# A change to a kernel

A Trainium2 kernel in Tile. Each change is traced through the code before it is run; then its result is given, and at the end why.

## The inputs

From the reference program:

~~~python
D_MODEL = 1024
BATCH = 1
SEQ = 256
DEPTH = 2
HG_HEADS = 4
HG_DK = 128
HG_DV = 128
HG_K = HG_HEADS * HG_DK
HG_V = HG_HEADS * HG_DV
HG_CHUNK = 64
SG_GROUPS = 4
SG_WIDTH = 512
SG_GROUP_DIM = SG_WIDTH // SG_GROUPS
SG_CHUNK = 128
D_FF = 2816
ALPHA = (2 * DEPTH) ** 0.25
BETA = (8 * DEPTH) ** -0.25
LN_EPS = 1e-5
RMS_EPS = 1e-6
D_IN = 2 * HG_K + 2 * HG_V + 2 * SG_WIDTH + 2 * D_MODEL
IN_SPLITS = (HG_K,
             2 * HG_K,
             2 * HG_K + HG_V,
             2 * HG_K + 2 * HG_V,
             2 * HG_K + 2 * HG_V + SG_WIDTH,
             2 * HG_K + 2 * HG_V + 2 * SG_WIDTH,
             2 * HG_K + 2 * HG_V + 2 * SG_WIDTH + D_MODEL)
D_MIX = D_MODEL
ATT_HEAD_DIM = 64
ATT_WIDTH = D_MIX // 2
ATT_HEADS = ATT_WIDTH // ATT_HEAD_DIM
DILATED_GROUPS = ((128, 1), (512, 4), (2048, 16))
ROPE_THETA = 500000.0
ROPE_DIM = ATT_HEAD_DIM // 4
MLSTM_WIDTH = D_MIX - ATT_WIDTH
MLSTM_HEADS = 4
MLSTM_HEAD_DIM = MLSTM_WIDTH // MLSTM_HEADS
def setup_inputs(seed=0):
    out = dict(first_inputs(seed))
    for name, value in second_inputs(seed + 1).items():
        if name != "x":
            out[name + "_2"] = value
    return out
def setup_inputs(seed=0):
    import zlib
    import numpy as np
    out = dict(_drawn_inputs(seed))
    spreads = {}
    factors = {'hg_norm_g': 22.792,
     'sg_ln_g': 31.261,
     'sg_ln_b': 30.067,
     'sg_bs': 3.69,
     'conv_b_2': 7.493}
    for name, (base, spread) in spreads.items():
        noise = np.random.default_rng([zlib.crc32(name.encode()), seed]).standard_normal(out[name].shape)
        drawn = base * np.exp(spread * noise) if base else spread * noise
        out[name] = __import__('jax').numpy.asarray(drawn.astype(out[name].dtype))
    for name, factor in factors.items():
        out[name] = (out[name] * factor).astype(out[name].dtype)
    return out
~~~

## The kernel

This version passes the check below. Parts that the changes do not touch are left out, as marked.

~~~python
import heapq
import math
from contextlib import ExitStack
import numpy as np
import concourse.bass as bass
import concourse.tile as tile
from concourse import mybir
from concourse._compat import with_exitstack
F32 = mybir.dt.float32
F32R = mybir.dt.float32r
U8 = mybir.dt.uint8
AF = mybir.ActivationFunctionType
ALU = mybir.AluOpType
AX = mybir.AxisListType
PSUM = bass.MemoryType.PSUM
P = 128
D = 1024
S = 256
FF = 2816
NG = FF // 256
ALPHA = 4.0**0.25
LN_EPS = 1e-5
RMS_EPS = 1e-6
BIG = 1e30
# ... lines 25 to 37 stand in the diff
    0, 128, 256, 768, 784, 800, 928, 1056, 1184,
)
def hs(h):
    return slice(h * P, (h + 1) * P)
class Core:
    def __init__(self, ctx, tc, a, out, order):
        self.tc, self.nc, self.a, self.out = tc, tc.nc, a, out
        self.order = order
# ... lines 46 to 57 stand in the diff
            for kind, n in (("ffn", 66), ("mixer1", 56) if what == "b1" else ("mixer2", 36), ("ffn", 66)):
                self.phase += [(kind, m) for m in range(n)]
        self.next_dma = self.next_split = 0
        self.stages, self.units = {}, {}
        self.n = 0
        self.clock = 0
        self.queue = []
        self.pos = [0, 0]
        self.x = [None, None]
        self.sh = {}
    def nm(self, s):
        self.n += 1
        return f"{s}_{self.n}"
# ... lines 71 to 77 stand in the diff
        heapq.heappush(self.queue, (self.clock + n, self.nm("later"), fn))
    def start(self, g):
        done = {"done": False}
        def go():
            n = next(g, None)
            if n is None:
                done["done"] = True
            else:
                self.later(n, go)
        go()
        return done
    def due(self):
        while self.queue and self.queue[0][0] <= self.clock:
            heapq.heappop(self.queue)[2]()
# ... lines 92 to 97 stand in the diff
            if n == "end":
                live[i] = False
            elif n is None:
                self.clock += 1
                self.due()
            else:
                free[i] = self.clock + n
# ... lines 105 to 111 stand in the diff
            else:
                i = None
# ... lines 114 to 126 stand in the diff
        while self.next_dma <= min(v, self.nunit - 1):
            t = self.stg.tile([P, 1024], F32, tag="stg", name=self.nm("stg"))
            self.nc.sync.dma_start(t, self.a["ws"][self.next_dma])
            self.stages[self.next_dma] = t
            self.next_dma += 1
    def split(self, u):
        while self.next_split <= min(u, self.nunit - 1):
            v = self.next_split
            self.fetch(v)
            w = self.stages.pop(v)
# ... lines 137 to 145 stand in the diff
                    self.nc.vector.tensor_sub(wl[h], half, wh[h])
            self.units[v] = (wh, wl)
            self.next_split += 1
            self.fetch(v + STAGES)
# ... lines 150 to 156 stand in the diff
    def to_T(self, src, name="xT"):
        tp = self.transposed(src)
        hi = self.slot((P, 512), F32R, name + "h")
        lo = self.slot((P, 512), F32R, name + "l")
        self.nc.scalar.activation(hi, tp, AF.Copy)
        self.nc.vector.tensor_sub(lo, tp, hi)
        return hi, lo
    def mm3(self, accs, xh, xl, wh, wl, start, stop):
# ... lines 165 to 178 stand in the diff
            if u == 3:
                fn(acc)
            yield
    def rows(self, i, ks, xT, accs, first, last):
        late = []
        for k in ks:
            wh, wl = self.units[self.pos[i]]
            xh, xl = xT(k)
            both = k <= last - TAIL
            cs = (0, 1) if both else (0,)
            self.mm3([accs[c] for c in cs], xh, xl, [wh[c] for c in cs], [wl[c] for c in cs],
                     k == first, k == last)
            if not both:
                late.append((xh, xl, wh, wl, k))
            if k == last:
                for xh, xl, wh, wl, k in late:
                    self.mm3([accs[1]], xh, xl, [wh[1]], [wl[1]], k == first, k == last)
            self.pos[i] += 1
            yield
    def part(self, *xT):
        def f(k):
            hi, lo = xT[k // 4]
            return hi[:, hs(k % 4)], lo[:, hs(k % 4)]
        return f
# ... lines 203 to 208 left out
        self.sh[key] = [self.row(src[512 * h:512 * h + 512]) for h in range(n)]
    def prepare(self, i, n, *what):
        if i == 0:
            for key, src in what:
                self.later(n, lambda key=key, src=src: self.prefetch(key, src))
    def rows_of(self, i, key):
        return self.sh[key] if i == 0 else self.sh.pop(key)
    def rsqrt(self, out, v, eps):
# ... lines 217 to 250 stand in the diff
            nc.vector.scalar_tensor_tensor(t[h], self.x[i][h], ALPHA, accs[h], op0=ALU.mult, op1=ALU.add)
            nc.vector.bn_stats(st[:, 6 * h:6 * h + 6], t[h])
        mv = self.small(2)
# ... lines 254 to 277 stand in the diff
    def gains(self, i, post, pre):
        pool = self.nc.gpsimd
        gp = self.rows_of(i, ("r",) + pre)
        xg = self.sh["xg", i] = [self.slot(name="xg") for _ in range(2)]
        if i == 0:
            self.sh["gg"] = [self.slot(name="gg") for _ in range(2)]
        for h in range(2):
# ... lines 285 to 325 stand in the diff
        xg = [self.slot(name="xg") for _ in range(2)]
# ... lines 327 to 336 stand in the diff
                if 0 <= t - s < n:
                    stages[s](t - s)
            yield step
# ... lines 340 to 346 stand in the diff
    def hgrn(self, i, l, z, res):
        nc = self.nc
        q, k, f, b, A = (self.slot(name=n) for n in ("q", "k", "f", "b", "A"))
        tp = self.transposed(z["zq"])
        nc.scalar.activation(q, tp, AF.Copy)
        yield 2
        tp = self.transposed(z["zf"])
        nc.scalar.activation(f, tp, AF.Sigmoid)
        nc.scalar.activation(k, tp, AF.Sigmoid, scale=-1.0)
# ... lines 356 to 368 left out
        ps = self.sm()
# ... lines 370 to 431 left out
        ss = self.small(4)
        junk = self.slot(name="junk")
# ... lines 434 to 439 left out
        rs = self.small(4)
# ... lines 441 to 459 left out
    def sgu(self, i, l, z, res):
# ... lines 461 to 466 left out
        gv = z["gv"]
        st = self.small(6)
        nc.vector.bn_stats(st, gv)
        mv = self.small(2)
        nc.vector.bn_aggr(mv, st)
        rs = self.small(1)
# ... lines 473 to 476 left out
        nc.vector.scalar_tensor_tensor(v, gv, rs, bb, op0=ALU.mult, op1=ALU.add)
        yield 2
        ps = self.sm()
# ... lines 480 to 482 left out
        for h in range(4):
            nc.vector.scalar_tensor_tensor(ub[:, hs(h)], ps[:, hs(h)],
                                           self.prm[:, PRM_BS + 4 * l + h:PRM_BS + 4 * l + h + 1],
# ... lines 486 to 492 stand in the diff
            def f(acc):
                z[name] = self.slot(name=name)
                nc.scalar.activation(z[name], acc, AF.Copy)
            return f
        def gelu(name, scale):
# ... lines 498 to 504 left out
                def tanh():
                    nc.scalar.activation(t, t, AF.Tanh, scale=math.sqrt(2 / math.pi) / scale)
# ... lines 507 to 522 left out
        def tanh(name):
            def f(acc):
                z[name] = self.slot(name=name)
                nc.scalar.activation(z[name], acc, AF.Tanh, scale=0.5)
            return f
        def branch(name, T, y):
            while T not in res:
                yield 1
            accs = self.accs()
            yield from self.rows(i, range(4), self.part(res[T]), accs, 0, 3)
            for h in range(2):
                t = self.slot(name="y")
                nc.vector.scalar_tensor_tensor(t, z[f"{name}{h}"], 1.0, accs[h], op0=ALU.add, op1=ALU.mult)
                if len(y) < 2:
                    y.append(t)
                else:
# ... lines 539 to 556 stand in the diff
        yield TURN
# ... lines 558 to 564 stand in the diff
        nc.vector.tensor_scalar_mul(hrs, rs, 0.5)
        def to_cv(name):
            def f(acc):
                if i == 0:
                    J[name] = [self.slot((P, 2, S), name="cv") for _ in range(2)]
                t = self.slot(name=name)
                nc.scalar.activation(t, acc, AF.Identity, scale=rs)
                def turn():
                    tp = self.transposed(t)
                    for n, cv in enumerate(J[name]):
                        nc.vector.tensor_copy(cv[:, :, P * i:P * i + P],
                                              tp[:, 256 * n:256 * n + 256].rearrange("p (k t) -> p k t", k=2))
                    if i == 1:
                        self.start(self.conv(l, J, name))
                self.later(2, turn)
            return f
        def gates(k):
# ... lines 582 to 591 stand in the diff
            nc.vector.scalar_tensor_tensor(gt, ps[:, 0:16], rs, self.gb[:, 16 * l:16 * l + 16],
                                           op0=ALU.mult, op1=ALU.add)
            if i == 1:
                self.later(2, lambda: self.start(self.gates(l, J)))
        def mv(acc):
# ... lines 597 to 616 left out
                def turn():
                    tp = self.transposed(t)
                    o = self.slot(name=name + "T")
                    nc.scalar.activation(o, tp, AF.Copy, scale=scale)
                    J[name, i] = o
# ... lines 622 to 628 left out
        def mo(acc):
            g, = self.rows_of(i, ("mg", l))
            t = self.slot(name="mo")
            nc.scalar.activation(t, acc, AF.Tanh, scale=hrs)
            def last():
# ... lines 634 to 654 stand in the diff
    def gates(self, l, J):
        nc = self.nc
        ig = self.slot((4, 2, S), name="gi")
        f = self.slot((4, 2, S), name="gf")
        for i in range(2):
            ps = self.sm()
# ... lines 661 to 668 left out
        nc.scalar.activation(e, e, AF.Exp, scale=-1.0)
# ... lines 670 to 673 left out
        G = self.slot((4, 2, S), name="gG")
        g = self.slot((4, 2, S), name="gg")
        turn = (lambda t: t[:, 0, :]), (lambda t: t[:, 1, ::-1])
# ... lines 677 to 684 left out
        ps = self.sm()
        for j in range(2):
            for d in range(2):
                for n, t in enumerate((g, c)):
                    o = ((n * 2 + j) * 2 + d) * 4
                    nc.tensor.transpose(ps[:, o:o + 4], t[:, d, hs(j)], self.ident[0:4, 0:4])
# ... lines 691 to 701 stand in the diff
            bia = self.prm[:, PRM_CB + 8 * l + kk:PRM_CB + 8 * l + kk + 1]
            eng.tensor_scalar(t, src, w(2), bia, op0=ALU.mult, op1=ALU.add)
            u = self.slot((P, S), name="cu") if eng is nc.gpsimd else None
            for j in (0, 1, 3, 4):
                to = slice(max(0, 2 - j), S - max(0, j - 2))
                at = slice(max(0, j - 2), S - max(0, 2 - j))
                if u is None:
                    eng.scalar_tensor_tensor(t[:, to], src[:, at], w(j), t[:, to], op0=ALU.mult, op1=ALU.add)
# ... lines 710 to 719 stand in the diff
            nc.scalar.activation(th, t, AF.Tanh, scale=0.5)
            ths.append(th)
# ... lines 722 to 726 left out
        if name == "mk":
            while ("vx", 1) not in J or "G" not in J:
                yield 1
            self.start(self.mlstm(l, J))
# ... lines 731 to 739 stand in the diff
                st = self.sm()
                for j in range(2):
                    nc.tensor.matmul(st[:, j * S:(j + 1) * S], pq["mk"][h][:, hs(j)], pq["mq"][h],
                                     start=True, stop=True)
# ... lines 744 to 751 stand in the diff
            nc.vector.tensor_tensor(W[n][:, 0:2, :], g2, tri.unsqueeze(1).to_broadcast([P, 2, P]), op=ALU.add)
# ... lines 753 to 764 left out
        def out(n):
# ... lines 766 to 779 left out
            for j in range(2):
                c = cell[j][:, hs(h)]
                if d == 0:
                    nc.vector.tensor_scalar(c, nd[:, j, 0:P], rec[:, j:j + 1], None, op0=ALU.mult)
# ... lines 784 to 809 stand in the diff
            J["cellT", i] = self.to_T(cell[i], "mT")
            yield 1
    def attention(self, l, J):
# ... lines 813 to 822 left out
                    nc.tensor.matmul(ps[:, hh * S + j * P:hh * S + j * P + P], J["aq", i][r, hs(head // 2)],
                                     J["ak", j][r, hs(head // 2)], start=True, stop=True)
# ... lines 825 to 835 left out
        def turn(n):
            lg, mx, sums = T[n]
            tp = self.transposed(lg.rearrange("p a s -> p (a s)"))
            pT = self.slot(name="pT")
            nc.scalar.activation(pT, tp, AF.Copy)
            nc.vector.reciprocal(sums, sums)
            T[n] = (pT, sums)
        def out(n):
# ... lines 844 to 853 left out
            if n % 4 == 3:
                def last():
                    J["attnT", i] = self.to_T(at[i], "mT")
                self.later(2, last)
# ... lines 858 to 869 stand in the diff
                nc.sync.dma_start(self.x[i][h], a["x"][i * P:(i + 1) * P, 512 * h:512 * h + 512])
        self.later(16, load_x)
        if i == 0:
            self.later(24, self.setup)
        ln = lambda l, n: ((("g", l, n), a["ln_g"][l, n]), (("b", l, n), a["ln_b"][l, n]))
        gain = lambda l, n: (("r", l, n), a["norm_gain_2"][l, n])
        order = list(self.order)
# ... lines 877 to 923 stand in the diff
        nc, a, cp = self.nc, self.a, self.cp
# ... lines 925 to 932 left out
    def bounds(self):
        nc, cp = self.nc, self.cp
# ... lines 935 to 943 left out
            nc.vector.tensor_mul(e[:, 4 * n:4 * n + 4], e[:, 4 * n:4 * n + 4], s)
# ... lines 945 to 950 stand in the diff
        nc, a, cp = self.nc, self.a, self.cp
        self.accs_live = 0
        self.nhalf = cp.tile([P, 4], F32, name="nhalf")
        self.mask = cp.tile([P, len(LEVELS) * 64], U8, name="mask")
# ... lines 955 to 964 stand in the diff
        def load(i, h):
            nc.sync.dma_start(self.xT0[i][h].rearrange("p (k t) -> p k t", k=4),
                              a["xT"][:, 4 * h:4 * h + 4, i * P:(i + 1) * P])
        nc.gpsimd.memset(self.nhalf, -0.5)
        load(0, 0)
# ... lines 970 to 984 stand in the diff
    return w.reshape(4, 2, P, c, 512).transpose(3, 0, 2, 1, 4).reshape(4 * c, P, 1024)
# ... lines 986 to 995 stand in the diff
    for what, l in order:
        if what == "b1":
# ... lines 998 to 1004 left out
            parts += _ffn(v["ffn2_w13"][l], v["ffn2_w2"][l])
        else:
# ... lines 1007 to 1013 stand in the diff
    c = np.zeros((P, C_N), np.float32)
    r = np.arange(P)
# ... lines 1016 to 1041 left out
    con, mask = _constants()
# ... lines 1043 to 1055 left out
def _build(inputs, order=_ORDER):
# ... lines 1057 to 1072 left out
~~~

## The check

Each version is built for the chip and then run in the instruction-level simulator with its race detector on. The run must end, and the outputs must be finite and agree with the reference within bounds. A version can fail by a data race, a semaphore race, a deadlock, NaN or inf, wrong values, a read of memory that it has not written, or a refusal by the build. The simulator fills memory that was never written with NaN and refuses most reads of bytes that still belong to an earlier tile. Tile gives a tile its slot at its first write; tiles of one tag take their slots in the order in which the code first writes them, while other ready work may be reordered; a deadlock over slots is found when the kernel is built.

## Change 1, to the kernel above

~~~diff
--- before.py
+++ after.py
@@ -25,13 +25,23 @@
 LEVELS = (64, 32, 16, 8, 4, 2, 1)
 LAG = 6
 LEAD = 2
+MORE = 3
+FIRST = 3
+RAMP = 3
+STEP = 1
 TAIL = 2
 LAGS = dict(ffn=9, mixer1=6, mixer2=6)
-STAGES = 3
-SLOTS = 90
-HG, AT, ML, CV = 3, 2, 2, 2
+STAGES = 4
+SLOTS = 31
+RING = 12
+HG = 3
+AT = 1
+ML = 2
+CV = 3
+CP = 2
 NORM = 5
 TURN = 1
+OWN = 2
 BLOCKS = ((0, 4), (4, 8), (8, 11))
 PRM_BS, PRM_LB, PRM_CW, PRM_CB, PRM_N = 0, 8, 16, 96, 112
 C_ID, C_ONE, C_LC, C_COS, C_SIN, C_TF, C_TB, C_TL, C_N = (
@@ -46,12 +56,12 @@
         p = lambda n, b, **k: ctx.enter_context(tc.tile_pool(name=n, bufs=b, **k))
         self.cp = p("cp", 1)
         self.stg = p("stg", STAGES)
+        self.whp = p("whp", 4 * RING)
         self.sp = p("sp", SLOTS)
         self.vp = p("vp", 2)
-        self.st = p("st", 8)
+        self.st = p("st", 12)
         self.big = p("big", 4, space=PSUM)
-        self.grp = p("grp", 2, space=PSUM)
-        self.tpp = p("tpp", 2, space=PSUM)
+        self.grp = p("grp", 4, space=PSUM)
         self.nunit = a["ws"].shape[0]
         self.phase = []
         for what, _ in order:
@@ -71,7 +81,9 @@
     def slot(self, shape=(P, 512), dt=F32, name="s"):
         return self.sp.tile(list(shape), dt, tag="s", name=self.nm(name))
     def small(self, cols, name="m"):
-        return self.st.tile([P, cols], F32, tag=f"m{cols}", name=self.nm(name))
+        return self.st.tile([P, cols], F32, tag=f"m{cols}", name=self.nm(name), bufs=12 if cols < 4 else 8)
+    def pin(self, ins):
+        return self.tc.keep_in_program_order(ins)
     def bank(self, pool, tag, shape=(P, 512)):
         return pool.tile(list(shape), F32, tag=tag, name=self.nm(tag))
     def later(self, n, fn):
@@ -92,6 +104,15 @@
     def run_all(self):
         gens = [self.tokens(0), self.tokens(1)]
         live, free = [True, True], [0, 0]
+        def part(i, h):
+            hi, lo = (t[:, i, 512 * h:512 * h + 512] for t in (self.xh, self.xl))
+            self.pin(self.nc.scalar.activation(hi, self.xT0[i][h], AF.Copy))
+            self.pin(self.nc.vector.tensor_sub(lo, self.xT0[i][h], hi))
+        for h in range(2):
+            part(0, h)
+            self.split(h)
+        for h in range(2):
+            part(1, h)
         self.split(LEAD)
         def step(i):
             n = next(gens[i], "end")
@@ -105,7 +126,7 @@
         while any(live):
             ready = [live[i] and free[i] <= self.clock for i in range(2)]
             lag = self.pos[0] - self.pos[1]
-            if ready[1] and (lag >= min(LAG, self.max_lag()) or not ready[0]):
+            if ready[1] and (lag >= min(LAG, self.max_lag(), 1 + self.pos[0] // 4) or not ready[0]):
                 i = 1
             elif ready[0] and lag <= self.max_lag():
                 i = 0
@@ -114,13 +135,18 @@
                 self.clock += 1
                 self.due()
             if i is not None:
-                self.split(max(self.pos[0] + LEAD, self.pos[i] + 1))
+                self.split(self.pos[i] + 1)
+                self.split(min(self.pos[0] + self.lead(), self.next_split + STEP - 1))
                 step(i)
             for u in [u for u in self.units if u < min(self.pos)]:
                 del self.units[u]
         while self.queue:
             self.clock += 1
             self.due()
+    def lead(self):
+        kind, n = self.phase[min(self.pos[0], self.nunit - 1)]
+        left = dict(ffn=66, mixer1=56, mixer2=36)[kind] - n
+        return LEAD + (MORE if n < FIRST else max(0, MORE - left // RAMP))
     def max_lag(self):
         return LAGS[self.phase[min(self.pos[0], self.nunit - 1)][0]]
     def fetch(self, v):
@@ -137,9 +163,11 @@
             wh, wl = [], []
             for h in range(2):
                 half = w[:, h * 512:h * 512 + 512]
-                wh.append(self.slot((P, 512), F32R, "wh"))
-                wl.append(self.slot((P, 512), F32R, "wl"))
-                self.nc.scalar.activation(wh[h], half, AF.Copy)
+                wh.append(self.whp.tile([P, 512], F32R, tag="w", name=self.nm("wh")))
+                wl.append(self.whp.tile([P, 512], F32R, tag="w", name=self.nm("wl")))
+                r = self.nc.scalar.activation(wh[h], half, AF.Copy)
+                if v < 3:
+                    self.pin(r)
                 if h and self.pool_share(*self.phase[v]):
                     self.nc.gpsimd.tensor_tensor(wl[h], half, wh[h], op=ALU.subtract)
                 else:
@@ -150,7 +178,7 @@
     def pool_share(self, kind, n):
         return kind == "mixer2" and 8 <= n < 28 and n % 3 == 2
     def transposed(self, src, n=4):
-        tp = self.bank(self.tpp, "tp")
+        tp = self.bank(self.grp, "g")
         for j in range(n):
             self.nc.tensor.transpose(tp[:, hs(j)], src[:, hs(j)], self.ident)
         return tp
@@ -165,14 +193,19 @@
         for q, (a, b) in enumerate(((xh, wh), (xh, wl), (xl, wh))):
             for c in range(len(accs)):
                 self.nc.tensor.matmul(accs[c], a, b[c], start=start and q == 0, stop=stop and q == 2)
-    def group(self, i, xT, fn, extra=None):
-        acc = self.bank(self.grp, "grp")
+    def to_x(self, i, srcs):
+        for h, src in enumerate(srcs):
+            tp = self.transposed(src)
+            hi, lo = (t[:, i, 512 * h:512 * h + 512] for t in (self.xh, self.xl))
+            self.nc.scalar.activation(hi, tp, AF.Copy)
+            self.nc.vector.tensor_sub(lo, tp, hi)
+    def group(self, i, fn, extra=None):
+        acc = self.bank(self.grp, "g")
         for u in range(4):
             wh, wl = self.units[self.pos[i]]
             for j in range(2):
                 k = 2 * u + j
-                hi, lo = xT[k // 4]
-                self.mm3([acc], hi[:, hs(k % 4)], lo[:, hs(k % 4)], [wh[j]], [wl[j]], k == 0, k == 7)
+                self.mm3([acc], self.xh[:, i, hs(k)], self.xl[:, i, hs(k)], [wh[j]], [wl[j]], k == 0, k == 7)
                 if extra:
                     extra(k)
             self.pos[i] += 1
@@ -217,34 +250,104 @@
         n = v.shape[1]
         self.nc.vector.tensor_scalar_add(out, v, eps)
         self.nc.gpsimd.tensor_tensor(out, out, self.nhalf[:, 0:n], op=ALU.pow)
-    def ffn(self, i, xT, rs):
-        nc = self.nc
-        accs = self.accs()
-        for g0, g1 in BLOCKS:
-            hT = {}
-            def hidden(acc, g):
-                sg = self.slot(name="sg")
-                nc.scalar.activation(sg[:, 0:256], acc[:, 0:256], AF.Silu, scale=1.0 if rs is None else rs)
-                nc.vector.scalar_tensor_tensor(sg[:, 256:512], acc[:, 256:512], 0.5 if rs is None else rs,
-                                               sg[:, 0:256], op0=ALU.mult, op1=ALU.mult)
-                def turn():
-                    tp = self.transposed(sg[:, 256:512], 2)
-                    t = self.slot((P, 512), F32R, "hT")
-                    nc.scalar.activation(t[:, 0:256], tp[:, 0:256], AF.Copy)
-                    nc.vector.tensor_sub(t[:, 256:512], tp[:, 0:256], t[:, 0:256])
-                    hT[g] = t
-                self.later(2, turn)
-            for g in range(g0, g1):
-                yield from self.group(i, xT, lambda acc: hidden(acc, g))
-            def part(k):
-                t, j = hT[k // 2], k % 2
-                return t[:, hs(j)], t[:, hs(2 + j)]
-            yield from self.rows(i, range(2 * g0, 2 * g1), part, accs, 0, 2 * NG - 1)
+    def ffn(self, i, rs):
+        nc = self.nc
+        J = self.sh["ffn"] = {} if i == 0 else self.sh["ffn"]
+        accs = J["accs", i] = self.accs()
+        def hidden(acc, g):
+            sg = self.slot(name="sg")
+            nc.scalar.activation(sg[:, 0:256], acc[:, 0:256], AF.Silu, scale=1.0 if rs is None else rs)
+            if rs is None:
+                nc.vector.scalar_tensor_tensor(sg[:, 256:512], acc[:, 256:512], 0.5, sg[:, 0:256],
+                                               op0=ALU.mult, op1=ALU.mult)
+            else:
+                nc.vector.tensor_mul(sg[:, 256:512], acc[:, 256:512], sg[:, 0:256])
+            def turn():
+                tp = self.transposed(sg[:, 256:512], 2)
+                t = self.slot((P, 512), F32R, "hT")
+                nc.scalar.activation(t[:, 0:256], tp[:, 0:256], AF.Copy)
+                nc.vector.tensor_sub(t[:, 256:512], tp[:, 0:256], t[:, 0:256])
+                for c in range(2):
+                    J["h", i, 2 * g + c] = t[:, hs(c)], t[:, hs(2 + c)]
+            self.later(2, turn)
+        for g in range(OWN):
+            yield from self.group(i, lambda acc: hidden(acc, g))
+        if i == 1:
+            yield from self.joint(J, rs)
+        while "done" not in J:
+            yield 1
+        g0, g1 = BLOCKS[-1]
+        yield from self.rows(i, range(2 * g0, 2 * g1), lambda k: J["h", i, k], accs, 0, 2 * NG - 1)
         return accs
-    def ln_residual(self, i, accs, l, n):
+    def joint(self, J, rs):
+        nc = self.nc
+        for n, (g0, g1) in enumerate(BLOCKS):
+            for g in range(max(g0, OWN), g1):
+                acc = [self.bank(self.grp, "g") for _ in range(2)]
+                for u in range(4):
+                    p, c = divmod(u, 2)
+                    wh, wl = self.units[self.pos[1]]
+                    out = acc[p][:, 256 * c:256 * c + 256].rearrange("p (i t) -> p i t", i=2)
+                    for k in range(8):
+                        for q, (w, x) in enumerate(((wh, self.xh), (wl, self.xh), (wh, self.xl))):
+                            nc.tensor.matmul(out, w[k // 4][:, hs(k % 4)], x[:, :, hs(k)],
+                                             start=k + q == 0, stop=k == 7 and q == 2)
+                    self.both(1)
+                    if u == 3:
+                        self.gate(J, acc, g, rs)
+                    yield
+            if n == len(BLOCKS) - 1:
+                break
+            for k in range(2 * g0, 2 * g1):
+                wh, wl = self.units[self.pos[1]]
+                for i in range(2):
+                    xh, xl = J["h", i, k]
+                    self.mm3(J["accs", i], xh, xl, wh, wl, k == 0, False)
+                self.both(1)
+                yield
+        J["done"] = True
+    def both(self, n):
+        for i in range(2):
+            self.pos[i] += n
+        self.clock += n
+    def gate(self, J, acc, g, rs):
+        nc = self.nc
+        sg = self.slot(name="sg")
+        if rs is None:
+            nc.scalar.activation(sg, acc[0], AF.Silu)
+            nc.vector.scalar_tensor_tensor(sg, acc[1], 0.5, sg, op0=ALU.mult, op1=ALU.mult)
+        else:
+            v = lambda t: t.rearrange("p (c t) -> p c t", c=2)
+            nc.vector.tensor_tensor(v(sg), v(acc[0]), self.rsb.unsqueeze(1).to_broadcast([P, 2, S]), op=ALU.mult)
+            nc.scalar.activation(sg, sg, AF.Silu)
+            nc.vector.tensor_mul(sg, acc[1], sg)
+        hi, lo = self.slot((P, 512), F32R, "hTh"), self.slot((P, 512), F32R, "hTl")
+        nc.scalar.activation(hi, sg, AF.Copy)
+        nc.vector.tensor_sub(lo, sg, hi)
+        for i in range(2):
+            for c in range(2):
+                o = slice(256 * c + 128 * i, 256 * c + 128 * i + 128)
+                J["h", i, 2 * g + c] = hi[:, o], lo[:, o]
+    def spread(self, i, rs):
+        nc = self.nc
+        t = self.slot((P, P), name="dg")
+        nc.vector.tensor_scalar(t, self.ident, rs, None, op0=ALU.mult)
+        ps = self.bank(self.grp, "g")
+        nc.tensor.matmul(ps[:, 0:P], self.ones, t, start=True, stop=True)
+        nc.scalar.activation(self.rsb[:, hs(i)], ps[:, 0:P], AF.Copy)
+    def pre_gains(self, i, ln, pre):
+        gp = self.rows_of(i, ("r",) + pre)
+        if i == 0:
+            for n in "gb":
+                t = self.sh[n + "r"] = [self.slot(name=n + "r") for _ in range(2)]
+                for h in range(2):
+                    self.nc.gpsimd.tensor_tensor(t[h], self.sh[(n,) + ln][h], gp[h], op=ALU.mult)
+    def ln_residual(self, i, accs, l, n, pre=None):
         nc = self.nc
         g = self.rows_of(i, ("g", l, n))
         b = self.rows_of(i, ("b", l, n))
+        if pre:
+            gr, br = self.rows_of(i, "gr"), self.rows_of(i, "br")
         st = self.small(12)
         t = [self.slot(name="t") for _ in range(2)]
         for h in range(2):
@@ -254,24 +357,31 @@
         nc.vector.bn_aggr(mv, st)
         rs = self.small(1)
         self.rsqrt(rs, mv[:, 1:2], LN_EPS)
-        xs = [self.slot(name="x") for _ in range(2)]
-        for h in range(2):
-            nc.vector.scalar_tensor_tensor(t[h], t[h], mv[:, 0:1], g[h], op0=ALU.subtract, op1=ALU.mult)
-            nc.vector.scalar_tensor_tensor(xs[h], t[h], rs, b[h], op0=ALU.mult, op1=ALU.add)
-        self.x[i] = xs
+        def norm(h, g, b):
+            u, x = self.slot(name="t"), self.slot(name="x")
+            nc.vector.scalar_tensor_tensor(u, t[h], mv[:, 0:1], g[h], op0=ALU.subtract, op1=ALU.mult)
+            nc.vector.scalar_tensor_tensor(x, u, rs, b[h], op0=ALU.mult, op1=ALU.add)
+            return x
+        xs = [norm(h, *((gr, br) if pre else (g, b))) for h in range(2)]
         self.accs_live -= 1
         yield NORM
-        xT = [self.to_T(t) for t in xs]
+        self.to_x(i, xs)
+        rs2 = None
+        if pre:
+            xs = [norm(h, g, b) for h in range(2)]
+            rs2 = self.rsq2(self.sumsq(xs))
+            self.later(4, lambda: self.spread(i, rs2))
+        self.x[i] = xs
         yield TURN
-        return xT
-    def sumsq(self, srcs):
+        return rs2
+    def sumsq(self, srcs, scale=1.0 / 32.0):
         ss = self.small(2)
         junk = self.slot(name="junk")
         for h in range(2):
-            self.nc.scalar.activation(junk, srcs[h], AF.Square, scale=1.0 / 32.0, accum_out=ss[:, h:h + 1])
+            self.nc.scalar.activation(junk, srcs[h], AF.Square, scale=scale, accum_out=ss[:, h:h + 1])
         return ss
-    def rsq2(self, ss):
-        rs = self.small(1)
+    def rsq2(self, ss, rs=None):
+        rs = self.small(1) if rs is None else rs
         self.nc.vector.scalar_tensor_tensor(rs, ss[:, 0:1], RMS_EPS, ss[:, 1:2], op0=ALU.add, op1=ALU.add)
         self.nc.gpsimd.tensor_tensor(rs, rs, self.nhalf[:, 0:1], op=ALU.pow)
         return rs
@@ -285,41 +395,52 @@
             pool.tensor_tensor(xg[h], self.x[i][h], gp[h], op=ALU.mult)
             if i == 0:
                 pool.tensor_tensor(self.sh["gg"][h], self.sh[("r",) + post][h], gp[h], op=ALU.mult)
-    def rms(self, i, accs, post, pre, half):
+    def rms(self, i, accs, post, pre, fac, spread):
         nc = self.nc
         x = self.x[i]
         g = self.rows_of(i, ("r",) + post)
         if pre:
             xg, gg = self.sh.pop(("xg", i)), self.rows_of(i, "gg")
-        r, rg = [None, None], [None, None]
-        def times(t, h, g):
-            if half:
-                nc.vector.scalar_tensor_tensor(t, accs[h], 0.5, g[h], op0=ALU.mult, op1=ALU.mult)
+        def times(h, g):
+            t = self.slot(name="r")
+            if fac is not None:
+                nc.vector.scalar_tensor_tensor(t, accs[h], fac[:, 0:1], g[h], op0=ALU.mult, op1=ALU.mult)
             else:
                 nc.vector.tensor_mul(t, accs[h], g[h])
-        ss = self.sumsq(accs)
+            return t
+        new = [self.slot(name="x") for _ in range(2)]
+        def add(h, t=None):
+            t = times(h, g) if t is None else t
+            nc.vector.scalar_tensor_tensor(new[h], t, rs, x[h], op0=ALU.mult, op1=ALU.add)
+            if h:
+                self.accs_live -= 1
+        ss = self.sumsq(accs, 1.0 / 32.0 if fac is None else fac[:, 1:2])
+        rg = [times(h, gg if pre else g) for h in range(2)]
+        rs = self.rsq2(ss)
+        self.x[i] = new
+        if not pre:
+            add(0, rg[0])
+            add(1, rg[1])
+            return None
         for h in range(2):
-            r[h] = self.slot(name="r")
-            times(r[h], h, g)
-            if pre:
-                rg[h] = self.slot(name="rg")
-                times(rg[h], h, gg)
-        rs = self.rsq2(ss)
-        new = [self.slot(name="x") for _ in range(2)]
-        if pre:
-            for h in range(2):
-                nc.vector.scalar_tensor_tensor(xg[h], rg[h], rs, xg[h], op0=ALU.mult, op1=ALU.add)
+            nc.vector.scalar_tensor_tensor(xg[h], rg[h], rs, xg[h], op0=ALU.mult, op1=ALU.add)
         for h in range(2):
-            nc.vector.scalar_tensor_tensor(new[h], r[h], rs, x[h], op0=ALU.mult, op1=ALU.add)
-        self.x[i] = new
-        self.accs_live -= 1
-        if not pre:
-            return None
+            self.later(h + 1, lambda h=h: add(h))
         yield NORM
-        xT = [self.to_T(t) for t in xg]
-        rs = self.rsq2(self.sumsq(new))
+        self.to_x(i, xg)
+        rs2 = self.small(1)
+        def factor():
+            self.rsq2(self.sumsq(new), rs2)
+            if spread:
+                self.later(4, lambda: self.spread(i, rs2))
+        self.later(1, factor)
         yield TURN
-        return xT, rs
+        return rs2
+    def factors(self, rs):
+        t = self.small(2)
+        for c, f in enumerate((0.5, 1.0 / 32.0)):
+            self.nc.vector.tensor_scalar_mul(t[:, c:c + 1], rs, f)
+        return t
     def first_rms(self, i, pre):
         x = self.x[i]
         gp = self.rows_of(i, ("r",) + pre)
@@ -327,10 +448,11 @@
         for h in range(2):
             self.nc.vector.tensor_mul(xg[h], x[h], gp[h])
         yield NORM
-        xT = [self.to_T(t) for t in xg]
+        self.to_x(i, xg)
         rs = self.rsq2(self.sumsq(x))
+        self.later(16, lambda: self.spread(i, rs))
         yield TURN
-        return xT, rs
+        return rs
     def pipeline(self, n, stages, step):
         for t in range(n + len(stages) - 1):
             for s in reversed(range(len(stages))):
@@ -340,7 +462,7 @@
     def sm(self, shape=(P, 512)):
         if self.accs_live < 2:
             return self.bank(self.big, "big", shape)
-        return self.bank(self.tpp, "tp", shape)
+        return self.bank(self.grp, "g", shape)
     def accs(self):
         self.accs_live += 1
         return [self.bank(self.big, "big") for _ in range(2)]
@@ -486,7 +608,7 @@
                                            z["u"][:, hs(h)], op0=ALU.add, op1=ALU.mult)
         yield 2
         res["ubT"] = self.to_T(ub, "ubT")
-    def mixer1(self, i, xT, l):
+    def mixer1(self, i, l):
         nc = self.nc
         z, res = {}, {}
         def evac(name):
@@ -539,18 +661,18 @@
                     nc.vector.tensor_add(y[h], y[h], t)
             self.accs_live -= 1
         for name, fn in (("zq", evac), ("zf", evac), ("zi", evac)):
-            yield from self.group(i, xT, fn(name))
+            yield from self.group(i, fn(name))
         self.later(1, lambda: self.start(self.hgrn(i, l, z, res)))
-        yield from self.group(i, xT, gelu("gv", 0.5))
-        yield from self.group(i, xT, gelu("u", 0.25))
+        yield from self.group(i, gelu("gv", 0.5))
+        yield from self.group(i, gelu("u", 0.25))
         self.start(self.sgu(i, l, z, res))
-        yield from self.group(i, xT, zg)
+        yield from self.group(i, zg)
         y = []
         for h in range(2):
-            yield from self.group(i, xT, tanh(f"b{h}"))
+            yield from self.group(i, tanh(f"b{h}"))
         yield from branch("b", "ubT", y)
         for h in range(2):
-            yield from self.group(i, xT, tanh(f"a{h}"))
+            yield from self.group(i, tanh(f"a{h}"))
         yield from branch("a", "oaT", y)
         yield TURN
         yT = [self.to_T(t, "yT") for t in y]
@@ -558,7 +680,7 @@
         accs = self.accs()
         yield from self.rows(i, range(8), self.part(*yT), accs, 0, 7)
         return accs
-    def mixer2(self, i, xT, rs, l):
+    def mixer2(self, i, rs, l):
         nc = self.nc
         J = self.sh.setdefault(("J", l), {})
         hrs = self.small(1)
@@ -582,10 +704,9 @@
             if k == 0:
                 J["gp", i] = self.sm()
             ps = J["gp", i]
-            hi, lo = xT[k // 4]
             w = self.wg[:, (8 * l + k) * 16:(8 * l + k + 1) * 16]
-            nc.tensor.matmul(ps[:, 0:16], hi[:, hs(k % 4)].bitcast(F32), w, start=k == 0, stop=False)
-            nc.tensor.matmul(ps[:, 0:16], lo[:, hs(k % 4)].bitcast(F32), w, start=False, stop=k == 7)
+            nc.tensor.matmul(ps[:, 0:16], self.xh[:, i, hs(k)].bitcast(F32), w, start=k == 0, stop=False)
+            nc.tensor.matmul(ps[:, 0:16], self.xl[:, i, hs(k)].bitcast(F32), w, start=False, stop=k == 7)
             if k < 7:
                 return
             gt = J["gt", i] = self.small(16)
@@ -634,21 +755,21 @@
                 nc.vector.scalar_tensor_tensor(t, t, 1.0, g, op0=ALU.add, op1=ALU.mult)
                 J["mo", i] = t
             self.later(1, last)
-        yield from self.group(i, xT, to_cv("mq"))
-        yield from self.group(i, xT, to_cv("mk"), gates)
-        yield from self.group(i, xT, mv)
-        yield from self.group(i, xT, rot("ak", 1.0))
-        yield from self.group(i, xT, rot("aq", 0.125))
-        yield from self.group(i, xT, av)
-        yield from self.group(i, xT, mo)
+        yield from self.group(i, to_cv("mq"))
+        yield from self.group(i, to_cv("mk"), gates)
+        yield from self.group(i, mv)
+        yield from self.group(i, rot("ak", 1.0))
+        yield from self.group(i, rot("aq", 0.125))
+        yield from self.group(i, av)
+        yield from self.group(i, mo)
+        while ("attnT", i) not in J:
+            yield 1
+        accs = self.accs()
+        yield from self.rows(i, range(4), self.part(J.pop(("attnT", i))), accs, 0, 7)
         while ("cellT", i) not in J:
             yield 1
-        accs = self.accs()
-        yield from self.rows(i, range(4), self.part(J.pop(("cellT", i))), accs, 0, 7)
-        while ("attnT", i) not in J:
-            yield 1
-        attn = J.pop(("attnT", i))
-        yield from self.rows(i, range(4, 8), self.part(None, attn), accs, 0, 7)
+        cell = J.pop(("cellT", i))
+        yield from self.rows(i, range(4, 8), self.part(None, cell), accs, 0, 7)
         if i == 1:
             del self.sh["J", l]
         return accs
@@ -691,11 +812,14 @@
         cols = self.small(32)
         nc.scalar.activation(cols[:, 0:16], ps[:, 0:16], AF.Copy)
         nc.scalar.activation(cols[:, 16:32], ps[:, 16:32], AF.Exp, scale=-1.0)
-        J["G"] = (G, cols)
+        Gh, Gl = self.slot((4, 2, S), F32R, "Gh"), self.slot((4, 2, S), F32R, "Gl")
+        nc.scalar.activation(Gh, G, AF.Copy)
+        nc.vector.tensor_sub(Gl, G, Gh)
+        J["G"] = (Gh, Gl, cols)
     def conv(self, l, J, name):
         nc = self.nc
         tiles = [self.slot((P, 2, S), name="qk") for _ in range(2)]
-        def part(kt, eng):
+        def part(kt, eng, step):
             t, src = tiles[kt // 2][:, kt % 2], J[name][kt // 2][:, kt % 2]
             kk = kt + (4 if name == "mk" else 0)
             w = lambda j: self.prm[:, PRM_CW + (8 * l + kk) * 5 + j:PRM_CW + (8 * l + kk) * 5 + j + 1]
@@ -710,10 +834,14 @@
                 else:
                     eng.tensor_scalar(u[:, to], src[:, at], w(j), None, op0=ALU.mult)
                     eng.tensor_tensor(t[:, to], t[:, to], u[:, to], op=ALU.add)
-        part(3, nc.gpsimd)
+                if step:
+                    yield step
+        side = self.start(part(3, nc.gpsimd, CP))
         for kt in range(3):
-            part(kt, nc.vector)
+            yield from part(kt, nc.vector, 0)
             yield CV
+        while not side["done"]:
+            yield 1
         ths = []
         for t in tiles:
             th = self.slot((P, 2, S), name="th")
@@ -731,9 +859,10 @@
     def mlstm(self, l, J):
         nc = self.nc
         cell = [self.slot(name="cell") for _ in range(2)]
-        G, cols = J["G"]
+        Gh, Gl, cols = J["G"]
         pq = {n: J["pq", n] for n in ("mq", "mk")}
         W, ssb = {}, {}
+        ss, junk = [self.small(4) for _ in range(2)], self.slot((P, P), name="junk")
         def scores(n):
             h, d = divmod(n, 2)
             if d == 0:
@@ -744,8 +873,9 @@
                 ssb[h] = self.slot((P, 2, 2, P), name="ssb")
                 nc.scalar.activation(ssb[h].rearrange("p a b c -> p (a b c)"), st, AF.Copy, scale=0.25 * P**-0.5)
             gb = self.sm()
-            nc.tensor.matmul(gb[:, 0:S], self.ident[0:4, h:h + 1].to_broadcast([4, P]), G[:, d, :],
-                             start=True, stop=True)
+            for g in (Gh, Gl):
+                nc.tensor.matmul(gb[:, 0:S], self.identr[0:4, h:h + 1].to_broadcast([4, P]), g[:, d, :],
+                                 start=g is Gh, stop=g is Gl)
             tri = self.con[:, C_TF:C_TF + P] if d == 0 else self.con[:, C_TB:C_TB + P]
             W[n] = self.slot((P, 3, P), name="W")
             g2 = gb[:, 0:S].rearrange("p (j t) -> p j t", j=2)
@@ -784,26 +914,21 @@
                 else:
                     nc.vector.scalar_tensor_tensor(c, nd[:, j, 0:P], rec[:, j:j + 1], c,
                                                    op0=ALU.mult, op1=ALU.add)
+            def squares():
+                for j in range(2):
+                    nc.scalar.activation(junk, cell[j][:, hs(h)], AF.Square, scale=2 * P**-0.5,
+                                         accum_out=ss[j][:, h:h + 1])
+            if d == 1:
+                self.later(1, squares)
         yield from self.pipeline(8, (scores, exps, mults, out), ML)
-        J["mlstm"] = True
-        r4, ss = [], []
+        yield 1
         for i in range(2):
-            s = self.small(4)
-            junk = self.slot(name="junk")
-            for h in range(4):
-                nc.scalar.activation(junk[:, hs(h)], cell[i][:, hs(h)], AF.Square, scale=P**-0.5,
-                                     accum_out=s[:, h:h + 1])
-            ss.append(s)
-        for i in range(2):
-            r = self.small(4)
-            self.rsqrt(r, ss[i], RMS_EPS)
-            r4.append(r)
+            self.rsqrt(ss[i], ss[i], 4 * RMS_EPS)
         while ("mo", 1) not in J:
             yield 1
         for i in range(2):
-            nc.vector.tensor_scalar_mul(r4[i], r4[i], 0.5)
             for h in range(4):
-                nc.vector.scalar_tensor_tensor(cell[i][:, hs(h)], cell[i][:, hs(h)], r4[i][:, h:h + 1],
+                nc.vector.scalar_tensor_tensor(cell[i][:, hs(h)], cell[i][:, hs(h)], ss[i][:, h:h + 1],
                                                J["mo", i][:, hs(h)], op0=ALU.mult, op1=ALU.mult)
         yield 1
         for i in range(2):
@@ -858,12 +983,7 @@
         yield from self.pipeline(8, (scores, exps, turn, out), AT)
     def tokens(self, i):
         nc, a = self.nc, self.a
-        xT = []
-        for h in range(2):
-            hi, lo = self.slot((P, 512), F32R, "xTh"), self.slot((P, 512), F32R, "xTl")
-            nc.scalar.activation(hi, self.xT0[i][h], AF.Copy)
-            nc.vector.tensor_sub(lo, self.xT0[i][h], hi)
-            xT.append((hi, lo))
+        rs = None
         self.x[i] = [self.slot(name="x") for _ in range(2)]
         def load_x():
             for h in range(2):
@@ -877,47 +997,47 @@
         if order[0][0] == "b2":
             load_x()
             self.prefetch(("r", order[0][1], 0), a["norm_gain_2"][order[0][1], 0]) if i == 0 else None
-        fresh = True
+        fresh = order[0][0] == "b2"
         for m, (what, l) in enumerate(order):
             nxt = order[m + 1] if m + 1 < len(order) else None
             if what == "b1":
                 self.prepare(i, 40, *ln(l, 0))
-                accs = yield from self.ffn(i, xT, None)
-                xT = yield from self.ln_residual(i, accs, l, 0)
+                accs = yield from self.ffn(i, None)
+                yield from self.ln_residual(i, accs, l, 0)
                 if i == 0:
                     self.later(6, lambda: self.lower(l))
                 self.prepare(i, 16, (("sgg", l), a["sg_ln_g"][l]), (("sgb", l), a["sg_ln_b"][l]),
                              (("hgn", l), a["hg_norm_g"][l]))
                 self.prepare(i, 60, *ln(l, 1))
-                accs = yield from self.mixer1(i, xT, l)
-                xT = yield from self.ln_residual(i, accs, l, 1)
+                accs = yield from self.mixer1(i, l)
+                yield from self.ln_residual(i, accs, l, 1)
                 self.prepare(i, 40, *ln(l, 2))
-                if nxt and nxt[0] == "b2":
-                    self.prepare(i, 60, gain(nxt[1], 0))
-                accs = yield from self.ffn(i, xT, None)
-                xT = yield from self.ln_residual(i, accs, l, 2)
-                fresh = True
+                pre = (nxt[1], 0) if nxt and nxt[0] == "b2" else None
+                if pre:
+                    self.prepare(i, 60, gain(*pre))
+                    self.later(72, lambda: self.pre_gains(i, (l, 2), pre))
+                accs = yield from self.ffn(i, None)
+                rs = yield from self.ln_residual(i, accs, l, 2, pre)
+                fresh = False
             else:
                 if fresh:
-                    xT, rs = yield from self.first_rms(i, (l, 0))
+                    rs = yield from self.first_rms(i, (l, 0))
                     fresh = False
                 def ahead(n, post, pre):
                     self.prepare(i, n, gain(*post), *([gain(*pre)] if pre else []))
                     if pre:
                         self.later(n + 12, lambda: self.gains(i, post, pre))
                 ahead(60, (l, 1), (l, 2))
-                accs = yield from self.ffn(i, xT, rs)
-                xT, rs = yield from self.rms(i, accs, (l, 1), (l, 2), True)
+                accs = yield from self.ffn(i, rs)
+                rs = yield from self.rms(i, accs, (l, 1), (l, 2), self.factors(rs), False)
                 self.prepare(i, 8, (("mg", l), a["mlstm_norm_gain_2"][l]))
                 ahead(40, (l, 3), (l, 4))
-                accs = yield from self.mixer2(i, xT, rs, l)
-                xT, rs = yield from self.rms(i, accs, (l, 3), (l, 4), False)
+                accs = yield from self.mixer2(i, rs, l)
+                rs = yield from self.rms(i, accs, (l, 3), (l, 4), None, True)
                 pre = (nxt[1], 0) if nxt else None
                 ahead(60, (l, 5), pre)
-                accs = yield from self.ffn(i, xT, rs)
-                r = yield from self.rms(i, accs, (l, 5), pre, True)
-                if nxt:
-                    xT, rs = r
+                accs = yield from self.ffn(i, rs)
+                rs = yield from self.rms(i, accs, (l, 5), pre, self.factors(rs), True)
         for h in range(2):
             nc.sync.dma_start(self.out[0, i * P:(i + 1) * P, 512 * h:512 * h + 512], self.x[i][h])
     def setup(self):
@@ -945,6 +1065,7 @@
         nc.vector.tensor_sub(lb[:, 0:4], e[:, 0:4], e[:, 0:4])
         nc.vector.tensor_add(lb[:, 4:8], e[:, 0:4], e[:, 4:8])
         nc.vector.tensor_sub(lb[:, 4:8], lb[:, 4:8], e[:, 0:4])
+        self.pin(nc.vector.tensor_copy(self.identr, self.ident[0:4, 0:4]))
         nc.vector.tensor_scalar_max(self.lbf, lb, 2.0**-63)
         nc.vector.tensor_scalar(self.oml, lb, -1.0, 1.0, op0=ALU.mult, op1=ALU.add)
     def run(self):
@@ -955,10 +1076,14 @@
         self.prm = cp.tile([P, PRM_N], F32, name="prm")
         self.wg = cp.tile([P, 256], F32, name="wg")
         self.gb = cp.tile([P, 32], F32, name="gb")
+        self.identr = cp.tile([4, 4], F32R, name="identr")
         self.one256 = cp.tile([4, S], F32, name="one256")
         self.lbm, self.lbs = (cp.tile([P, 4], F32, name=n) for n in ("lbm", "lbs"))
         self.lbe, self.lb, self.lbf, self.oml = (cp.tile([P, 8], F32, name=n) for n in ("lbe", "lb", "lbf", "oml"))
         self.con = cp.tile([P, C_N], F32, name="con")
+        self.xh = cp.tile([P, 2, D], F32R, name="xh")
+        self.xl = cp.tile([P, 2, D], F32R, name="xl")
+        self.rsb = cp.tile([P, S], F32, name="rsb")
         self.ident = self.con[:, C_ID:C_ID + P]
         self.ones = self.con[:, C_ONE:C_ONE + P]
         self.xT0 = [[self.slot(name="xT0") for _ in range(2)] for _ in range(2)]
@@ -970,15 +1095,17 @@
         self.fetch(0)
         load(0, 1)
         self.fetch(1)
-        nc.sync.dma_start(self.con, a["con"])
-        self.fetch(STAGES - 1)
         load(1, 0)
         load(1, 1)
+        self.fetch(2)
+        nc.sync.dma_start(self.ident, a["con"][:, C_ID:C_ID + P])
+        self.fetch(STAGES - 1)
+        self.later(12, lambda: nc.sync.dma_start(self.con[:, P:], a["con"][:, P:]))
         self.run_all()
 @with_exitstack
 def kernel_body(ctx: ExitStack, tc: tile.TileContext, a: dict, out: bass.AP, order):
     core = Core(ctx, tc, a, out, order)
-    with tc.manual_schedule(engines=None):
+    with tc.manual_schedule(engines={mybir.EngineType.SP,mybir.EngineType.Pool}):
         core.run()
 def _cols(w, n=512):
     c = w.shape[1] // 512
@@ -986,10 +1113,13 @@
 def _pairs(w):
     w = w.reshape(1024, 2, NG, 256).transpose(0, 2, 1, 3).reshape(1024, 2 * FF)
     return _cols(w)
+def _chunks(w):
+    w = w.reshape(8, P, 2, NG, 2, P).transpose(3, 2, 4, 1, 0, 5)
+    return w.reshape(4 * NG, P, 1024)
 def _rows(w):
     return w.reshape(-1, P, 1024)
 def _ffn(w_in, w_out):
-    w_in, w_out = _pairs(w_in), _rows(w_out)
+    w_in, w_out = np.concatenate([_pairs(w_in)[:4 * OWN], _chunks(w_in)[4 * OWN:]], 0), _rows(w_out)
     return [w for a, b in BLOCKS for w in (w_in[4 * a:4 * b], w_out[2 * a:2 * b])]
 def _stream(v, order):
     parts = []
@@ -1007,7 +1137,7 @@
             parts += _ffn(v["ffn_w_in_2"][l, 0], v["ffn_w_out_2"][l, 0])
             w = v["mix_w_in_2"][l]
             parts += [_cols(w[:, s:s + 512]) for s in (1536, 2048, 2560, 512, 0, 1024, 3072)]
-            parts += [_rows(np.roll(v["mix_w_out_2"][l], 512, 0))]
+            parts += [_rows(v["mix_w_out_2"][l])]
             parts += _ffn(v["ffn_w_in_2"][l, 1], v["ffn_w_out_2"][l, 1])
     return np.concatenate(parts, 0)
 def _constants():
~~~

### Trace

1. Hunks in order.
 - Constants: STAGES 4, SLOTS 31, RING 12, OWN 2, AT 1, CV 3.
 - Pools: new `whp` with 48 bufs, `grp` 4 banks replacing `grp` 2 plus `tpp` 2, `st` 12 bufs for small widths.
 - `pin`, an early split of x into `xh`/`xl`, a `lead()` rule.
 - Weights take tag "w"; transposes and groups share tag "g".
 - `ffn` becomes OWN groups per token plus `joint`, `gate`, `spread` into `rsb`.
 - `pre_gains`, `ln_residual`, `rms`, `factors`: norm factors deferred, adds issued through `later`.
 - `mixer2`: attention rows first, no roll of the weights.
 - `gates`/`mlstm`: G as `Gh`, `Gl` with `identr`; squares moved into the pipeline.
 - `conv`: the Pool part becomes a side generator.
 - Loads: `con` in two DMAs; manual schedule for SP and Pool only; `_chunks` layout.

2. Does SBUF still fit? Changes: `sp` -59*2048 = -120832, `whp` +48*2048 = +98304, `stg` +4096, `xh` and `xl` +16384, `rsb` +1024, `identr` +32, and 8 more small tiles of padded 32 bytes, +256. The sum is -736 bytes, below the version that passed. PSUM: `big` 4 plus `grp` 4 gives 8 banks, the number the Trainium skill's PSUM page allows.

3. Are `xh`/`xl` written before they are read? `part(0, h)` and `part(1, h)` run before any token step and fill `[:, i, 512h:512h+512]` for i 0..1, h 0..1, all 1024 columns. Later `to_x` fills the same ranges. In `joint`, `x[:, :, hs(k)]` has shape [128, 2, 128], needing both tokens. Token 1 enters after its own 8 units, and token 0 has passed its own `to_x`. Written under that name both times.

4. Do both positions agree in `joint`? At the start the lag limit is `1 + self.pos[0] // 4`: token 0 steps to 1, token 1 to 1, and so on. Token 0 reaches 8 and then yields 1 until "done", so it stays there. Token 1 reaches 8 and uses `units[self.pos[1]]`; `both(1)` moves both. Trips: block (0,4) runs groups 2, 3 (8 units) and rows 0..7; block (4,8) 16 units and rows 8..15; block (8,11) 12 units, then break. That is 8+16+24+12 = 60, and the last rows 16..21 give 66, the phase length.

5. After "done" token 1 runs its first row at once, giving lag -1. Unit deletion uses `min(self.pos)`, so token 0's unit survives. Token 0 then leads again.

6. Does `_chunks` match? `reshape(8, P, 2, NG, 2, P).transpose(3, 2, 4, 1, 0, 5)` gives group, gate/up, c, row, k, column. Unit `u` splits by `divmod(u, 2)` into p and c, and `w[k // 4][:, hs(k % 4)]` takes the 128 columns of k. The output is hidden by token, 256 columns per c. `gate` slices `256*c + 128*i`, the same layout. Rows 2g+c of `w_out` match.

7. Does the second `start=True` in one bank spoil the first half? The Trainium skill's PSUM page says `first_mm` clears the bits of the bank, not data. The c=0 sum receives its stop before the c=1 start in program order. Tile keeps two TensorE instructions on one bank in queue order, so the engine no longer being manual does not interleave them. The finished 256 columns keep their values.

8. Deferred factors: `hidden` and `gate` apply rs once, inside SiLU. The up half lacks rs, which is one number per token. `factors(rs)` gives 0.5*rs and rs/32; `times` uses the first and `sumsq` the second, so both output and mean square recover rs. For `rs is None` the 0.5 stays as before.

9. Is `rsb` filled in time? `spread` comes at 4 or 16 clocks after the factor; the first `gate` for group 2 comes after both tokens' 8 own units plus 4 joint units at two clocks each, at least 24. `gate` reads [128, 2, 256] through a broadcast of 256 columns, both halves written. Only one operand of that multiply is in PSUM, as VectorE needs.

10. Is `rs2` in `rms` read before `factor`? It is queued at +1 and the token is freed at +1 by TURN. Each clock increment is followed by `due()` before the next readiness test, including after `both`. `new[0]` and `new[1]` are written at +1 and +2, while NORM is 5. So writes precede the read.

11. mLSTM: squares scaled by `2 * P**-0.5` give 4 times the mean; with 4*RMS_EPS the power -0.5 yields half the inverse root, replacing the removed multiply by 0.5. The last `squares` is queued at +1 and the pipeline ends with yield ML = 2, then yield 1. `identr` is a copy of `ident` made in `bounds`; its call is in unprinted lines. F32R operands on both sides carry G as two parts.

12. Output order: `part(attn)` for k 0..3, `part(None, cell)` for 4..7. The roll by 512 is gone, so the two swaps cancel. The removed `J["mlstm"]` has no printed reader; the start of `attention` stands in omitted lines.

13. Can the weight ring jam? In a mixer, lag 6 and lead 5 span `pos1..pos0+5`, 12 units, 48 tiles, exactly RING. At lag 7 a thirteenth unit may be queued before token 1 uses its oldest. ScalarE and VectorE are not in manual order, so that write may wait while others run, and the releasing matmuls do not read it. SP and Pool stay in program order, which leaves some risk.

14. Do 31 general slots suffice? Late in mixer2: x 4, xg 4, gg 2, post gain 2, mo 2, cell 2, q/k 4, Gh/Gl 2, W about 3, ssb 2, junk 1, near 28. Attention tiles add to that if they overlap. With lines missing, the total cannot be formed; this is the main doubt.

15. Weighing: no value, order or space fault follows from the printed lines. The riskiest new access is the joint read of `xh[:, :, hs(k)]`, closed by token 0 having run its own groups before `while "done" not in J`. A slot deadlock remains possible but is not shown, so the forecast is a pass.

Verdict before the run: it passes the check (chance of passing: 66 in 100).

### Result

The version passed the check.

## Why change 1 passed

A near version was refused by the build:

~~~text
ValueError: Not enough space for pool "st" with 4.5 kb per partition, max_allocated=0 in MemoryType.SB. There was 2.84375 kb per partition left
  Pool allocated at kernel.py:56
  line 1200, in kernel: nc, arrays = _build(inputs)
  line 1196, in _build: kernel_body(tc, aps, out, order)
~~~

From that version to this one (the hunks that bear on the fault; 3 others are left out):

~~~diff
--- before.py
+++ after.py
@@ -33,5 +33,5 @@
 LAGS = dict(ffn=9, mixer1=6, mixer2=6)
 STAGES = 4
-SLOTS = 32
+SLOTS = 31
 RING = 12
 HG = 3
@@ -82,5 +82,5 @@
         return self.sp.tile(list(shape), dt, tag="s", name=self.nm(name))
     def small(self, cols, name="m"):
-        return self.st.tile([P, cols], F32, tag=f"m{cols}", name=self.nm(name))
+        return self.st.tile([P, cols], F32, tag=f"m{cols}", name=self.nm(name), bufs=12 if cols < 4 else 8)
     def pin(self, ins):
         return self.tc.keep_in_program_order(ins)
~~~

The tightest place is SBUF space. The near version had `SLOTS = 32` and gave every width in `st` 12 buffers. The build needed 4.5 KiB (4608 bytes) for `st` and had 2.84375 KiB (2912 bytes).

The code's widths are 1, 2, 4, 6, 12, 16 and 32, padded to 32 bytes. One set takes 32+32+32+32+64+64+128 = 384 bytes, and 12 sets give exactly the 4608 in the message.

This version has `bufs=12 if cols < 4 else 8`. That makes 12×64 + 8×320 = 3328 bytes. `SLOTS = 31` frees one 2048-byte slot, so 4960 bytes are left if every other SBUF pool was already placed (likely). The spare is 1632 bytes. The `bufs` edit alone would not suffice, since 3328 exceeds 2912. The slot alone would, since 4608 is below 4960, though that mix was not run. The rule is the message's: a pool must fit in what is left of the partition.

Against the passing kernel, the growth of `whp`, `stg`, `xh`, `xl`, `rsb`, `identr` and `st` is paid by the 59 removed slots: the net is -736 bytes.

The joint groups also hold: each 256-column sum in a bank ends with `stop=k == 7 and q == 2` before the next `start`, which by the PSUM page clears bits and not data.

On a chip. No chip run of this version is shown, and a pass in the simulator leaves that open.

The trace in hindsight. The forecast was right. Step 2 decided it: its -736 recounts exactly.

Step 9 is false in "at least 24": token 0 may have finished its 8 own units before token 1 resumes. That leaves token 1's 8 units plus 7 clocks to `gate`, since `both(1)` runs just before it, so 15. This still exceeds the 5 clocks that `rms` needs (1 for `factor`, 4 for `spread`).

Step 14's "near 28" is a guess over left-out lines, and step 11 rested on an unprinted call of `bounds`. The result settles the doubts of steps 13 and 14: the build found no deadlock with 48 weight tiles and 31 slots.

To carry over. When a change trades general slots for dedicated pools, add up each SBUF pool in bytes with padding. Count a pool's buffers once per tag, because a larger default multiplies over every width that passes no `bufs=` of its own.
